# A change to a kernel

A Trainium2 kernel in raw Bass. Each change is traced through the code before it is run; then its result is given, and at the end why.

## The inputs

From the reference program:

~~~python
D_MODEL = 1024
BATCH = 1
SEQ = 512
DEPTH = 2
GRID_W = 64
CTX_LEN = 256
N_EVEN = (DEPTH + 1) // 2
N_ODD = DEPTH // 2
N_MOD = 6
ATT_WIDTH = D_MODEL // 2
HY_WIDTH = D_MODEL - ATT_WIDTH
ATT_V_DIM = 128
ATT_HEADS = ATT_WIDTH // ATT_V_DIM
ATT_QK_DIM = ATT_V_DIM // 2
Q_COLS = ATT_HEADS * 2 * ATT_QK_DIM
K_COLS = ATT_HEADS * 2 * ATT_QK_DIM
V_COLS = ATT_HEADS * ATT_V_DIM
KV_START = Q_COLS
HY_START = Q_COLS + K_COLS + V_COLS
HY_COLS = 3 * HY_WIDTH
IN_COLS = HY_START + HY_COLS
Q_BLOCK = 128
ROPE_BASE = 10000.0
HY_POS_EMB = 33
HY_FILTER_HIDDEN = 64
HY_SHORT_CONV = 3
HY_DECAY_TARGET = 1e-2
HY_FAST_DECAY_PCT = 0.3
HY_SLOW_DECAY_PCT = 1.5
HY_FILTER_STD = 0.005
POOL_WINDOWS = (2, 4, 8, 16)
POOL_GROUPS = len(POOL_WINDOWS)
POOL_GROUP_DIM = D_MODEL // POOL_GROUPS
D_FF = 4 * D_MODEL
NORM_EPS = 1e-6
SUBLN_EPS = 1e-5
LRU_WIDTH = D_MODEL
LRU_BLOCKS = 8
LRU_BLOCK_W = LRU_WIDTH // LRU_BLOCKS
CONV_W = 4
LRU_C = 8.0
MLA_HEADS = 8
QK_NOPE = 128
QK_ROPE = 64
def setup_inputs(seed=0):
    out = dict(first_inputs(seed))
    for name, value in second_inputs(seed + 1).items():
        if name != "x":
            out[name + "_2"] = value
    return out
def setup_inputs(seed=0):
    import zlib
    import numpy as np
    out = dict(_drawn_inputs(seed))
    spreads = {}
    factors = {'norm1_g': 3.292,
     'mix_b_out': 6.543,
     'lam_q1': 7.462,
     'lam_k1': 3.005,
     'lam_q2': 8.0,
     'lam_k2': 6.724,
     'subln_g': 5.003,
     'hy_conv_b': 8.0,
     'hy_pos_b1': 8.0,
     'hy_freq1': 8.0,
     'hy_pos_b2': 7.807,
     'hy_freq2': 8.0,
     'pool_scale': 4.847,
     'conv_b_2': 4.994,
     'lru_ba_2': 47.095,
     'lru_bx_2': 21.934,
     'q_norm_g_2': 8.0,
     'kv_norm_g_2': 8.0,
     'final_norm_g_2': 26.456}
    for name, (base, spread) in spreads.items():
        noise = np.random.default_rng([zlib.crc32(name.encode()), seed]).standard_normal(out[name].shape)
        drawn = base * np.exp(spread * noise) if base else spread * noise
        out[name] = jnp.asarray(drawn.astype(out[name].dtype))
    for name, factor in factors.items():
        out[name] = (out[name] * factor).astype(out[name].dtype)
    return out
~~~

## The kernel

This version passes the check below. Parts that the changes do not touch are left out, as marked.

~~~python
import math
import numpy as np
import concourse.bass as bass
from concourse import mybir
D, T, C = 1024, 512, 256
P = 128
KD = D // P
FF = 4 * D
F2 = -(-8 * D // (3 * 256)) * 256
SLOT = 2048
RING = 3
ADA_COLS = 384
# ... lines 13 to 15 left out
MODS_N = 6 * D // P
# ... lines 17 to 22 left out
POOL = (2, 4, 8, 16)
PAD = max(POOL) // 2
POOL_COLS = P - 2 * PAD
POOL_N = -(-T // POOL_COLS)
def pool_from(i):
    return min(max(POOL_COLS * i - PAD, 0), T - P)
# ... lines 29 to 67 left out
def make_stages():
    stages, slot, evac, staged, taken = [], 0, 0, 0, 0
    for i, s in enumerate(_STAGES):
        st = Stage(i, *s)
        st.slot0, st.evac0, st.staged0, st.taken0 = slot, evac, staged, taken
# ... lines 73 to 79 left out
    for (i, s), count in zip(late, (1, 1, 3, 3, 5, 5, 3, 3, 3, 2, 1)):
# ... lines 81 to 83 left out
    for n, first in enumerate((5, 9, 18)):
        section = [(st, s) for st in stages[first:first + 4] for s in range(st.slots)][1:-1]
        for i, (st, s) in enumerate(section):
            at, to = (MODS_N * j // len(section) for j in (i, i + 1))
# ... lines 88 to 91 left out
        self.index, self.st, self.g0 = index, st, st.slot0
# ... lines 93 to 96 left out
        self.sem = ctx.enter_context(nc.semaphore(name))
        self.step, self.raised, self.seen = step, 0, {}
    def next(self, me, n=1):
        self.seen[me.name] = self.seen.get(me.name, 0) + n
        return self.seen[me.name] * self.step
# ... lines 102 to 104 left out
        self.done = Signal(nc, ctx, f"{name}_done")
    def count(self, ins, sig):
        sig.raised += 1
        self.last = (sig, sig.raised)
        return ins
    def own(self):
        sig, n = self.last
        return sig.sem, n * sig.step
def build(nc, a, out):
# ... lines 114 to 118 left out
    with ctx:
        base0 = (nc.sbuf_base + 31) // 32 * 32
        total = (nc.sbuf_bytes_remaining - 64) // 4
        ctx.enter_context(nc.sbuf_tensor("slab", [P, total], f32))
        cursor = [base0]
        def place(name, shape, dt=f32, at=None):
            size = 4 * int(np.prod(shape[1:]))
            where = cursor[0] if at is None else at
            if at is None:
                cursor[0] += (size + 31) // 32 * 32
                assert cursor[0] <= base0 + 4 * total, (name, cursor[0])
            return nc.alloc_sbuf_tensor_at(name, list(shape), dt, offset=where)
        h = place("residual", [P, KD, T])
        first_at = cursor[0]
        first_home = place("first_rows", [P, CTX_ADA_N, ADA_COLS])
        xh = place("x_hi", [P, KD, T], f32r, at=first_at)
        taps_sum = place("taps_sum", [P, 4, T], at=first_at + 4 * 4 * T)
        cursor[0] = first_at + 4 * KD * T
# ... lines 137 to 142 stand in the diff
        wh_at = cursor[0]
        wh = place("w_hi", [P, RING, SLOT], f32r)
        ring_f = place("ring_f32", [P, RING, 4, T], at=wh_at)
        small_at = cursor[0]
        small = place("small", [P, 8, T])
        big_at = cursor[0]
        big = place("big", [P, 32, T])
        ada_at = cursor[0]
        ada_w = place("ada_w", [P, 2, D])
        cond_row = place("cond_row", [P, D])
        extra = place("extra", [P, 6, T], at=ada_at)
        staging = place("staging", [P, 2, T])
        rstd = place("rstd", [P, T])
        sq = place("squares", [P, 2, T])
        t1 = place("t1", [P, T])
        ones = place("ones", [P, P])
# ... lines 159 to 163 left out
        mods = place("mods", [P, 2, 48])
# ... lines 165 to 167 left out
        gain = place("gain", [P, 8])
        gainc = place("gain_ctx", [P, 8])
        decay4 = place("lru_decay", [P, 16])
        cols = place("cols", [P, 32])
# ... lines 172 to 182 left out
        lamp, eps6, eps5, lame, neglam, postg = (cols[:, 0:2], cols[:, 2:3], cols[:, 3:4], cols[:, 4:6],
# ... lines 184 to 188 left out
        ps = ctx.enter_context(nc.psum_tensor("psum", [P, 8, T], f32))
        def B(i, n=T):
            return ps[:, i, 0:n]
# ... lines 192 to 194 left out
        def S(name, step=1):
            if name not in signals:
                signals[name] = Signal(nc, ctx, name, step)
            return signals[name]
        def L(name):
            return S(name, 16)
# ... lines 201 to 203 left out
        taken, hid_hi_ready = S("taken"), S("hid_hi_ready")
        slot_done = S("slot_done")
# ... lines 206 to 220 left out
        mixed, mlp1, mlp2 = stages[0:5], stages[5:9], stages[9:13]
        apart = (0, 1, mixed[4].slot0, mixed[4].slot0 + 1)
        hybrid = [stages[13:22], stages[22:31]]
        sites = [Site(n, *x) for n, x in enumerate((
# ... lines 225 to 231 left out
        sum_added = S("sum_added")
# ... lines 233 to 274 left out
        def fill_of(n):
            return uses1[2 * n:2 * n + 2] if 2 * n < len(uses1) else (None, None)
        for n, (hd, q) in enumerate(steps1):
            for name in (*fill_of(n), ("osum", hd - 1) if hd and q == 1 else None):
                if name:
                    fill_at[name] = len(fill_at) + 1
        fill_at["osum", HEADS1 - 1] = len(fill_at) + 1
# ... lines 282 to 288 stand in the diff
            me = engines["sync"]
            me.e = eng
            def load(dst, src, sig):
                me.count(eng.dma_start(dst, src).then_inc(L(sig).sem, 16), L(sig))
            def load_first_ada(n):
                b = n % ADA_DEEP
                if n >= ADA_DEEP:
# ... lines 296 to 298 left out
            def load_slot(st, s):
                g = st.slot0 + s
                if g >= RING:
                    eng.wait_ge(slot_done.sem, g - RING + 1)
                eng.dma_start(raw[:, g % RING, 0:st.floats], a["w%d" % st.index][s]).then_inc(w_loaded[g % RING].sem, 16)
            def load_stage(st, first=0):
                for s in range(first, st.slots):
                    load_slot(st, s)
            load(vec[:], a["vec"], "vec_loaded")
# ... lines 308 to 336 left out
            load(dft_in, a["dft_in"].rearrange("(k p) f -> p k f", p=P), "dft_loaded")
            eng.wait_ge(slot_done.sem, hy.slot0 + 6)
            load(dft_back, a["dft_back"].rearrange("k p t -> p k t"), "dft_back_loaded")
            eng.wait_ge(staging_used.sem, out1.staged0)
            for r in range(2):
                load(filter_w[64 * r:64 * r + 64], a["pos_w3"].rearrange("p (a n) -> p a n", a=2), "filter_w_loaded")
            eng.wait_ge(S("taps_used").sem, 4)
            load_slot(out1, 0)
            eng.wait_ge(S("fill_out").sem, fill_at["k", 1, 1, 1])
            load_slot(out1, 1)
            eng.wait_ge(S("conv_out").sem, 4)
            load(cond_row[:], a["c_row"], "row_loaded")
            load_stage(out1, 2)
            load_slot(mlp1[0], 0)
            load_slot(mlp1[0], 1)
            load_slot(mlp1[0], 2)
            load_slot(mlp1[0], 3)
            load(small[:, 4, :].bitcast(i32), a["pos2"], "pos2_loaded")
            load_stage(mlp1[0], 4)
            load_stage(mlp1[1])
# ... lines 357 to 367 stand in the diff
                load_stage(st, 2 if st is mlp2[0] else 0)
            for l in range(2):
                load_slot(hybrid[l][0], 0)
                load_slot(hybrid[l][0], 1)
                load_slot(hybrid[l][0], 2)
                load(small[:, 0:4, :], a["lru_w"][l].rearrange("p (a n) -> p a n", a=4), "lru_loaded")
                for st in hybrid[l][:4]:
                    load_stage(st, 3 if st is hybrid[l][0] else 0)
                load_slot(hybrid[l][4], 0)
                load_slot(hybrid[l][4], 1)
                for pair in range(HEADS2 // 2):
                    if pair:
                        eng.wait_ge(S("proj_out").sem, 9 * (4 * l + pair))
                    load(w_q, a["w_uq"][l, pair].rearrange("k p n -> p k n"), "proj_loaded")
                    load(w_k, a["w_ukv"][l, pair, :, 0:256], "proj_loaded")
                    load(w_v, a["w_ukv"][l, pair, :, 256:512], "proj_loaded")
                load_stage(hybrid[l][4], 2)
                if l == 0:
                    eng.wait_ge(S("values2").sem, HEADS2)
                    load(cond_row[:], a["c2_row"], "row_loaded")
# ... lines 388 to 392 left out
            eng.wait_ge(L("stored").sem, 16 * (KD))
# ... lines 394 to 424 left out
        def _(eng):
            me = engines["tensor"]
            me.e = eng
            mm = nc.tensor.matmul
# ... lines 429 to 470 left out
            def first_ada(n):
                eng.wait_ge(first_loaded[n % ADA_DEEP].sem, 32 * (n // ADA_DEEP + 1))
                for kk in range(KD):
                    q, at = 32 * (kk % 4), kk % 4 * ADA_COLS
# ... lines 475 to 483 left out
            def row_sums(site=None):
                eng.wait_ge(sum_added.sem, sum_added.next(me, 2 * (KD - 1) if site is merged else KD - 1))
                if site is merged:
                    mm(B(6), ones[:], t1[:], start=True, stop=False)
                    mm(B(6), eps_ones[:], first_sum, start=False, stop=True)
                    ins = mm(B(5), ones[:], first_sum, start=True, stop=True)
                else:
                    ins = mm(B(6), ones[:], t1[:], start=True, stop=True)
                me.count(ins.then_inc(S("ssq_ready").sem, 1), S("ssq_ready"))
# ... lines 493 to 516 left out
            def first_sum_of(n):
                eng.wait_ge(S("sq_summed").sem, 1 if n == T else 2)
                mm(B(6 if n == T else 7, n), ones[:], first_norms[n][0], start=True, stop=True).then_inc(S("first_summed").sem, 1)
            eng.wait_ge(S("consts_ready").sem, S("consts_ready").next(me))
            me.count(mm(ps[:, 6, 0:2], ones[0:64, :], lamp[0:64, :], start=True, stop=True).then_inc(S("lam_sums").sem, 1), S("lam_sums"))
# ... lines 522 to 543 left out
            eng.wait_ge(L("ident_loaded").sem, L("ident_loaded").next(me))
# ... lines 545 to 554 left out
            def fill_free():
                eng.wait_ge(S("fill_read").sem, S("fill_out").raised)
# ... lines 557 to 563 left out
            def filter_layer(n):
                fill_free()
                if n == 0:
                    eng.wait_ge(L("filter_loaded").sem, L("filter_loaded").next(me, 4))
# ... lines 568 to 577 left out
            def taps(t, half):
                fill_free()
                if t == 0 and half == 0:
                    eng.wait_ge(L("filter_w_loaded").sem, L("filter_w_loaded").next(me, 2))
# ... lines 582 to 584 left out
            def spectrum(of, part, f, odd):
                fill_free()
                if of == "u":
                    if (part, f, odd) == (0, 0, 0):
                        eng.wait_ge(L("dft_loaded").sem, L("dft_loaded").next(me))
# ... lines 590 to 593 left out
                at = 256 * part + f * P
# ... lines 595 to 606 left out
            def back(j):
                if j == 0:
                    eng.wait_ge(S("product_ready").sem, 2)
                    eng.wait_ge(L("dft_back_loaded").sem, L("dft_back_loaded").next(me))
                    eng.wait_ge(S("exp1").sem, 2 * len(steps1))
                    eng.wait_ge(S("turned1").sem, len(steps1))
                for odd in range(2):
                    at = slice(256 * odd, 256 * odd + 256)
# ... lines 615 to 625 left out
            for n, (hd, q) in enumerate(steps1):
# ... lines 627 to 637 left out
                for j in range(KEYS1 // P):
                    ins = nc.tensor.transpose(ps[:, 4 + j // 4, (j % 4) * P:(j % 4 + 1) * P],
                                              rows1(n)[:, j * P:(j + 1) * P], ident[:])
                me.count(ins.then_inc(S("turns1").sem, 1), S("turns1"))
                fill(fill_of(n)[1])
                if hd and q == 1:
                    osum1()
            values1(HEADS1 - 1)
            back(0)
            osum1()
            for j in range(1, 4):
# ... lines 649 to 671 stand in the diff
                    ins = mm(ps[:, 5 + n % 2, to], pool_z[:, i, n * P:(n + 1) * P], pool_band[:, g, i, 0:to.stop - to.start],
# ... lines 673 to 678 stand in the diff
                pool_window(2 * g)
                pool_window(2 * g + 1)
            mlp(mlp2)
            for l in range(2):
                products(hybrid[l][0], xh, xl)
                eng.wait_ge(L("lru_loaded").sem, L("lru_loaded").next(me))
                gates = [(st, s) for st in hybrid[l][1:4] for s in range(st.slots)]
                for n, (st, s) in enumerate(gates):
                    if n < KD:
                        t, bank = n, 4 + 2 * (n % 2)
# ... lines 689 to 691 left out
                        mm(B(bank), LRU_W[:, t, :], big[:, t, :], start=True, stop=True)
                        mm(B(bank + 1), LRU_W[:, 8 + t, :], big[:, t, :], start=True, stop=True).then_inc(S("gates_out").sem, 1)
                    if n == KD:
                        eng.wait_ge(S("latents_squared").sem, l + 1)
                        for k in range(2):
                            mm(B(4), ones[:], sq[:, k, :], start=k == 0, stop=k == 1)
                        mm(B(5), ones[:], latent2, start=True, stop=True).then_inc(S("latents_summed").sem, 1)
# ... lines 699 to 702 left out
                def proj2(pair, o):
                    if o == 0:
                        eng.wait_ge(L("proj_loaded").sem, L("proj_loaded").next(me, 3))
# ... lines 706 to 718 left out
                def scores2(i):
# ... lines 720 to 729 left out
                    mm(ps[:, 2 + n % 3, q * P:keys], ident_b, causal_b, start=False, stop=True).then_inc(S("scores2").sem, 1)
# ... lines 731 to 766 left out
        def _(eng):
# ... lines 768 to 770 left out
            def first_squares(tiles, n, at, loaded):
                for k, x in enumerate(tiles):
                    if k in loaded:
                        eng.wait_ge(L(loaded[k]).sem, 16)
                    if k >= 3 or at and k:
                        eng.wait_ge(S("sq_added").sem, at + k - 2 if k >= 3 else at)
                    act(sq[:, k % 2, 0:n] if k else first_norms[n][0], x, ACT.Square).then_inc(S("sq_ready").sem, 1)
            def first_scale(n, bank, i):
                eng.wait_ge(S("first_summed").sem, i)
                act(first_norms[n][1], B(bank, n), ACT.Sqrt, bias=eps6, scale=1.0 / D).then_inc(S("first_rooted").sem, 1)
            def row_copy(n):
                eng.wait_ge(ada_cols.sem, n + 1)
                act(first_rows[:, n, :], ps[:, n, 0:ADA_COLS], ACT.Copy).then_inc(ada_used.sem, 1)
            def norm_his(outs, tiles):
                for o, x in zip(outs, tiles):
                    eng.wait_ge(S("y_ready").sem, S("y_ready").next(me))
                    me.count(act(o, x, ACT.Copy).then_inc(S("hi_ready").sem, 1), S("hi_ready"))
                    eng.wait_ge(*me.own())
            def row_sigmoid(n):
                eng.wait_ge(L("row_loaded").sem, 16 * n)
# ... lines 791 to 797 stand in the diff
                        eng.wait_ge(sum_added.sem, before + 2 * m - 2)
                    act(sq[:, 0, :] if m else first_sum, h[:, m, :], ACT.Square)
                    act(sq[:, 1, :] if m else t1[:], h[:, m, :], ACT.Square,
                        scale=V("final_g", m)).then_inc(part_squared.sem, 1)
                else:
                    if m >= 3:
                        eng.wait_ge(sum_added.sem, before + m - 2)
# ... lines 805 to 810 stand in the diff
                eng.wait_ge(S("root_used").sem, S("root_ready").raised)
                eng.wait_ge(S("ssq_ready").sem, S("ssq_ready").next(me))
                me.count(act(rstd[:], B(6), ACT.Sqrt, bias=eps12[:] if site is merged else eps6,
                             scale=1.0 / D).then_inc(S("root_ready").sem, 1), S("root_ready"))
                if site is merged:
                    act(first_root, B(5), ACT.Sqrt, bias=eps6, scale=1.0 / D).then_inc(S("first_root").sem, 1)
            def scaled_his(site):
                root(site)
                split_hi(site.g0 + 2)
                shift = mods[:, site.buf, site.col:site.col + KD]
                for k in range(KD):
# ... lines 822 to 828 left out
                    me.count(act(xh[:, k, :], sq[:, k % 2, :], ACT.Identity, bias=shift[:, k:k + 1]).then_inc(S("hi_ready").sem, 1), S("hi_ready"))
                    eng.wait_ge(*me.own())
                eng.wait_ge(scaled.sem, 2 * site.index + 2)
            def split_hi(g):
# ... lines 833 to 835 left out
                act(wh[:, r, 0:st.floats], raw[:, r, 0:st.floats], ACT.Copy).then_inc(w_hi_ready.sem, 1)
# ... lines 837 to 853 left out
            def lru_in(s, o, r, dst):
                if s == 0:
                    return act(dst, sq[:, o, :], ACT.Identity, bias=shift_out[:, o:o + 1])
                return act(dst, B(2 * r + o), ACT.Copy)
            def angle_sine(st, s):
                if st is mlp1[1] and s in (2, 4):
                    eng.wait_ge(S("angles2").sem, S("angles2").next(me))
                    at = small[:, 5 if s == 2 else 6, :]
                    me.count(act(at, at, ACT.Sin).then_inc(S("sines2").sem, 1), S("sines2"))
            def mlp(section, site=None):
                for st in section:
                    if st is section[-1]:
                        ready_root()
                    for s in range(st.slots):
                        g, r = st.slot0 + s, (st.slot0 + s) % 2
                        split_ahead(st, s)
# ... lines 870 to 876 stand in the diff
                            for o in range(2):
                                q = st.staged0 + 2 * s + o
                                eng.wait_ge(staging_used.sem, q - 1)
                                if g in site_of:
                                    ins = act(staging[:, q % 2, :], sq[:, o, :], ACT.Relu, bias=shift_out[:, o:o + 1])
                                else:
                                    ins = act(staging[:, q % 2, :], B(2 * r + o), ACT.Relu)
# ... lines 884 to 886 left out
                        elif st.name == "gateup":
                            if g in site_of:
                                ins = act(staging[:, s % 2, :], sq[:, 0, :], ACT.Silu, bias=shift_out[:, 0:1])
# ... lines 890 to 894 left out
                            act(hid_h[:, s, :], t1[:], ACT.Copy).then_inc(hid_hi_ready.sem, 1)
            eng.wait_ge(L("vec_loaded").sem, L("vec_loaded").next(me))
# ... lines 897 to 901 left out
            me.count(act(sp[:, 0, :], sp[:, 1, :], ACT.Exp, scale=-1.0).then_inc(S("sp_exp").sem, 1), S("sp_exp"))
            eng.wait_ge(*me.own())
            eng.wait_ge(S("lam_sums").sem, S("lam_sums").next(me))
            me.count(act(lame, ps[:, 6, 0:2], ACT.Exp).then_inc(S("lam_exp").sem, 1), S("lam_exp"))
# ... lines 906 to 921 left out
            ident_f = ACT.Identity
            stage(mixed[0], lambda s, o, r, dst: act(dst, B(2 * r + o), ident_f, bias=q_bias[:, 2 * s + o:2 * s + o + 1],
                                                     scale=64 ** -0.5))
            stage(mixed[1], lambda s, o, r, dst: act(
                dst[:, 0:T if o < 2 else C], B(2 * r + o) if o < 2 else B(4 + 2 * r + o - 2, C), ident_f,
                bias=V("mix_b_in", 4 + 2 * s + o % 2)))
# ... lines 928 to 949 left out
            def oroot1(hd):
                eng.wait_ge(S("fill_out").sem, fill_at["osum", hd])
                eng.wait_ge(S("root_used").sem, S("root_ready").raised)
                me.count(act(rstd[:], B(7), ACT.Sqrt, bias=eps5, scale=1.0 / P).then_inc(S("fill_read").sem, 1), S("fill_read"))
                eng.wait_ge(S("fill_read").sem, fill_at["osum", hd])
                me.count(act(warm[:], eps5, ACT.Copy).then_inc(S("root_ready").sem, 1), S("root_ready"))
                eng.wait_ge(*me.own())
            def fill(use):
# ... lines 958 to 971 left out
                act(dst, B(7), ACT.Copy).then_inc(S("fill_read").sem, 1)
# ... lines 973 to 977 left out
            for j in range(4):
                eng.wait_ge(S("u_turns").sem, j + 1)
                act(u_cols[:, :, j * P:(j + 1) * P], B(4 + j).rearrange("p (t n) -> p t n", n=P), ACT.Copy).then_inc(S("u_turned").sem, 1)
            for n, (hd, q) in enumerate(steps1):
# ... lines 982 to 986 left out
                me.count(act(small[:, 0:6, q * P:(q + 1) * P],
                                        ps[:, 4:6, :].rearrange("p a t -> p (a t)")[:, 0:KEYS1].rearrange("p (j t) -> p j t", t=P),
                                        ACT.Copy).then_inc(S("turned1").sem, 1), S("turned1"))
# ... lines 990 to 1004 left out
            bias_out = V("mix_b_out", 0, 8)
            row_sigmoid(2)
            ready_root()
            for s in range(mixed[4].slots):
                evacuate(mixed[4], s, lambda s, o, r, dst: act(dst, B(2 * r + o), ident_f, bias=bias_out[:, 2 * s + o:2 * s + o + 1]))
                for m in (2 * s, 2 * s + 1):
                    eng.wait_ge(staging_used.sem, mixed[4].staged0 + m + 1)
# ... lines 1012 to 1034 stand in the diff
                scaled_his(sites[2 + 2 * l])
                stage(hybrid[l][0], lru_in)
                def lru_gates(t):
                    n, bank = KD * l + t, 4 + 2 * (t % 2)
                    eng.wait_ge(S("gates_out").sem, n + 1)
                    if t >= 2:
                        eng.wait_ge(S("tanh_used").sem, n - 1)
                        eng.wait_ge(S("in_gate_used").sem, n - 1)
                    if t == 1:
                        eng.wait_ge(staging_used.sem, hybrid[l][0].staged0 + KD)
                    me.count(act(tanh_of[t % 2], B(bank), ACT.Sigmoid, bias=V("ba%d" % l, t)).then_inc(me.done.sem, 1), me.done)
                    act(big[:, 29 + t % 2, :], B(bank + 1), ACT.Sigmoid, bias=V("bx%d" % l, t)).then_inc(S("gates_read").sem, 1)
                    eng.wait_ge(*me.own())
                    act(tanh_of[t % 2], tanh_of[t % 2], ACT.Tanh, scale=decay4[:, n:n + 1]).then_inc(S("tanh_ready").sem, 1)
                def lru_root(t):
                    eng.wait_ge(S("m2_ready").sem, KD * l + t + 1)
                    act(extra[:, 1 + t % 2, :], extra[:, 1 + t % 2, :], ACT.Sqrt, scale=-1.0).then_inc(S("m_ready").sem, 1)
# ... lines 1052 to 1056 left out
                def latent_roots():
                    eng.wait_ge(S("latents_summed").sem, l + 1)
                    eng.wait_ge(S("root_used").sem, S("root_ready").raised)
                    act(rstd[:], B(4), ACT.Sqrt, bias=eps6, scale=0.5 / P)
                    act(latent2, B(5), ACT.Sqrt, bias=eps6, scale=1.0 / P).then_inc(S("latent_roots").sem, 1)
# ... lines 1062 to 1079 left out
                def proj_take(pair, o):
# ... lines 1081 to 1087 left out
                    act(dst, B(count % 2, T if o < 5 else 256), ACT.Copy,
                        scale=192 ** -0.5 if o < 3 else 1.0).then_inc(S("proj_evacuated").sem, 1)
# ... lines 1090 to 1100 left out
                for i in range(steps2):
# ... lines 1102 to 1108 left out
                    act(extra[:, 0:q + 1, q * P:(q + 1) * P],
                        B(5 + n % 2, (q + 1) * P).rearrange("p (j t) -> p j t", t=P), ACT.Copy).then_inc(S("turned2").sem, 1)
# ... lines 1111 to 1122 left out
        def _(eng):
# ... lines 1124 to 1126 left out
            def inverse_root(n=T):
                eng.wait_ge(S("root_ready").sem, S("root_ready").next(me))
                me.count(v.reciprocal(rstd[:, 0:n], rstd[:, 0:n]).then_inc(me.done.sem, 1), me.done)
                eng.wait_ge(*me.own())
            def summed(tiles, n):
# ... lines 1132 to 1137 left out
                me.count(v.tensor_copy(cols[:, 10:11], cols[:, 30:31]).then_inc(S("sq_summed").sem, 1), S("sq_summed"))
            def normed(tiles, n, outs):
                r = first_norms[n][1]
                eng.wait_ge(S("first_rooted").sem, 1 if n == T else 2)
                me.count(v.reciprocal(r, r).then_inc(me.done.sem, 1), me.done)
# ... lines 1143 to 1171 left out
            def part_sum(m, site=None):
                eng.wait_ge(part_squared.sem, part_squared.next(me))
                if m and site is merged:
                    me.count(v.tensor_tensor(first_sum, first_sum, sq[:, 0, :], ALU.add).then_inc(sum_added.sem, 1), sum_added)
                    eng.wait_ge(*me.own())
                    me.count(v.tensor_tensor(t1[:], t1[:], sq[:, 1, :], ALU.add).then_inc(sum_added.sem, 1), sum_added)
                    eng.wait_ge(*me.own())
                elif m:
                    me.count(v.tensor_tensor(t1[:], t1[:], sq[:, m % 2, :], ALU.add).then_inc(sum_added.sem, 1), sum_added)
# ... lines 1181 to 1200 left out
            def scale_tiles(site):
# ... lines 1202 to 1204 left out
                me.count(v.tensor_copy(shift_out[:], ps[:, 4, 0:2]).then_inc(me.done.sem, 1), me.done)
# ... lines 1206 to 1208 left out
                for o in range(2):
                    me.count(v.tensor_tensor(sq[:, o, :], B(2 * (site.g0 % 2) + o), rstd[:], ALU.mult).then_inc(scaled.sem, 1), scaled)
                    eng.wait_ge(*me.own())
                root_free()
            def root_free():
                me.count(v.tensor_copy(cols[:, 31:32], cols[:, 30:31]).then_inc(S("root_used").sem, 1), S("root_used"))
                eng.wait_ge(*me.own())
# ... lines 1216 to 1220 left out
            def rope(dst, src, cos, sin, free=None):
                me.count(v.stream_shuffle(t1[:], src, [(j + 16) % 32 for j in range(32)]).then_inc(me.done.sem, 1), me.done)
# ... lines 1223 to 1225 left out
                me.count(v.tensor_tensor(t1[:], t1[:], sin, ALU.mult).then_inc(me.done.sem, 1), me.done)
# ... lines 1227 to 1273 left out
            def modulation(st, s):
                for layer, m, n in st.ada.get(s, []):
                    if layer >= 2 and m == 0:
                        eng.wait_ge(L("row_loaded").sem, 16 * (layer + 1))
                    at_n, loaded, nth = ada_place(n)
                    eng.wait_ge(loaded.sem, 16 * nth)
                    me.count(v.tensor_tensor_reduce(at_n, at_n, cond_row[:], 1.0, V("ada_b%d" % layer, m),
                                                    ALU.mult, ALU.add, mods[:, layer % 2, m:m + 1]).then_inc(ada_read.sem, 1), ada_read)
                    eng.wait_ge(*me.own())
            def rotary2(st, s):
                if st is mlp1[1] and s == 1:
                    eng.wait_ge(L("pos2_loaded").sem, L("pos2_loaded").next(me))
# ... lines 1286 to 1291 left out
                    me.count(reduce_angle(small[:, 5, :], sq[:, 0, :], 0.25, t1[:]).then_inc(S("angles2").sem, 1), S("angles2"))
                    eng.wait_ge(*me.own())
                if st is mlp1[1] and s == 3:
                    me.count(reduce_angle(small[:, 6, :], sq[:, 0, :], 0, t1[:]).then_inc(S("angles2").sem, 1), S("angles2"))
# ... lines 1296 to 1300 left out
            def mlp(section, gate, next_gain, site=None):
                buf, col = gate
                for st in section:
                    if st is section[-1]:
                        next_gain()
                    for s in range(st.slots):
                        g, r = st.slot0 + s, (st.slot0 + s) % 2
                        split_ahead(st, s)
                        if st.name == "up":
                            for o in range(2):
                                q, k = st.staged0 + 2 * s + o, 2 * s + o
                                eng.wait_ge(evacuated.sem, st.evac0 + 2 * s + o + 1)
                                used(v.tensor_tensor(t1[:], staging[:, q % 2, :], staging[:, q % 2, :], ALU.mult), q, wait=True)
                                eng.wait_ge(hid_hi_ready.sem, hid_hi_ready.next(me))
                                me.count(v.tensor_tensor(hid_l[:, k, :], t1[:], hid_h[:, k, :].bitcast(f32), ALU.subtract).then_inc(x_ready.sem, 1), x_ready)
                                eng.wait_ge(*me.own())
                        elif st.name == "gateup":
                            eng.wait_ge(evacuated.sem, st.evac0 + s + 1)
                            if g in site_of:
                                ins = v.scalar_tensor_tensor(t1[:], sq[:, 1, :], shift_out[:, 1:2], staging[:, s % 2, :],
                                                             ALU.add, ALU.mult)
                            else:
                                ins = v.tensor_tensor(t1[:], B(2 * r + 1), staging[:, s % 2, :], ALU.mult)
# ... lines 1324 to 1326 left out
                            me.count(v.tensor_tensor(hid_l[:, s, :], t1[:], hid_h[:, s, :].bitcast(f32), ALU.subtract).then_inc(x_ready.sem, 1), x_ready)
                            eng.wait_ge(*me.own())
                        else:
                            eng.wait_ge(slot_done.sem, g + 1)
                            me.count(v.scalar_tensor_tensor(h[:, s, :], B(2 * r), mods[:, buf, col + s:col + s + 1], h[:, s, :],
                                                            ALU.mult, ALU.add).then_inc(taken.sem, 1), taken)
                            eng.wait_ge(*me.own())
                            if st is section[-1]:
# ... lines 1335 to 1340 stand in the diff
                    for o in range(2):
                        m = 2 * s + o
                        staged(st, s, o, lambda x, q: used(
                            v.scalar_tensor_tensor(h[:, m, :], x, mods[:, buf, col + m:col + m + 1], h[:, m, :],
                                                   ALU.mult, ALU.add), q))
                    for o in range(2):
                        part_sum(2 * s + o, site)
# ... lines 1348 to 1364 left out
            def gains(dst, scale, g=None):
                if g is None:
                    me.count(v.tensor_scalar(dst, scale, 1.0, None, ALU.add).then_inc(me.done.sem, 1), me.done)
                    eng.wait_ge(*me.own())
                else:
                    me.count(v.scalar_tensor_tensor(dst, scale, 1.0, g, ALU.add, ALU.mult).then_inc(me.done.sem, 1), me.done)
# ... lines 1371 to 1373 left out
            me.count(v.memset(ones[:], 1.0).then_inc(me.done.sem, 1), me.done)
            eng.wait_ge(*me.own())
            me.count(v.memset(ps[:, 0:CTX_ADA_N, 0:ADA_COLS], 0.0).then_inc(me.done.sem, 1), me.done)
            eng.wait_ge(*me.own())
            me.count(v.memset(eps6, 1e-6).then_inc(me.done.sem, 1), me.done)
            eng.wait_ge(*me.own())
            me.count(v.memset(cols[:, 30:31], 0.0).then_inc(me.done.sem, 1), me.done)
# ... lines 1381 to 1387 left out
            eng.wait_ge(L("vec_loaded").sem, L("vec_loaded").next(me))
# ... lines 1389 to 1405 left out
            me.count(v.reciprocal(s, s).then_inc(me.done.sem, 1), me.done)
# ... lines 1407 to 1446 left out
            me.count(v.tensor_tensor(mods[:, 0, 0:3 * CTX_ADA_N], turned[:, :, 0], V("ada_b0", 0, 3 * CTX_ADA_N), ALU.add).then_inc(me.done.sem, 1), me.done)
# ... lines 1448 to 1455 left out
            eng.wait_ge(L("rope1_loaded").sem, L("rope1_loaded").next(me))
            eng.wait_ge(L("vbias_loaded").sem, L("vbias_loaded").next(me))
# ... lines 1458 to 1476 left out
            def max1(n, parts=(0, 1)):
                for c in parts:
                    at = 2 * (n % 2) + c
# ... lines 1480 to 1483 left out
            for s in range(6):
                for o in range(2):
# ... lines 1486 to 1489 left out
                    def conv(x, q):
# ... lines 1491 to 1496 left out
                        if j >= 8:
                            me.count(v.tensor_tensor(big[:, 12 + j, :], big[:, 12 + j, :], t1[:], ALU.mult).then_inc(me.done.sem, 1), me.done)
# ... lines 1499 to 1501 left out
            me.count(v.tensor_copy(cols[:, 29:30], cols[:, 30:31]).then_inc(S("proj1_ready").sem, 1), S("proj1_ready"))
            eng.wait_ge(*me.own())
            def combine1(n):
                at = 2 * (n % 2)
                eng.wait_ge(S("exp1").sem, S("exp1").next(me, 2))
                me.count(v.reciprocal(rsum[:, at:at + 2], sums[:, at:at + 2]).then_inc(me.done.sem, 1), me.done)
                eng.wait_ge(*me.own())
                me.count(v.tensor_tensor(rsum[:, at + 1:at + 2], rsum[:, at + 1:at + 2], neglam, ALU.mult).then_inc(me.done.sem, 1), me.done)
                eng.wait_ge(*me.own())
                me.count(v.tensor_scalar(rows1(n), rows1(n), rsum[:, at:at + 1], None, ALU.mult).then_inc(me.done.sem, 1), me.done)
# ... lines 1512 to 1515 left out
            def head1(hd):
                me.count(v.scalar_tensor_tensor(t1[:], B(6), postg, rstd[:], ALU.mult, ALU.mult).then_inc(S("root_used").sem, 1), S("root_used"))
                eng.wait_ge(*me.own())
                me.count(v.tensor_copy(xh[:, hd, :], t1[:]).then_inc(S("head1").sem, 1), S("head1"))
                eng.wait_ge(*me.own())
                me.count(v.tensor_tensor(xl[:, hd, :], t1[:], xh[:, hd, :].bitcast(f32), ALU.subtract).then_inc(x_ready.sem, 1), x_ready)
# ... lines 1522 to 1530 left out
            def tap_rows(t, half):
                eng.wait_ge(S("fill_out").sem, fill_at["tap", t, half])
                if t == 0 and half == 0:
                    eng.wait_ge(L("decay_loaded").sem, L("decay_loaded").next(me))
# ... lines 1535 to 1537 left out
                if half:
                    if t == 0:
                        me.count(v.memset(t1[0:1, :], 0.0).then_inc(me.done.sem, 1), me.done)
                        eng.wait_ge(*me.own())
                    me.count(v.tensor_tensor(taps_sum[:, t, :], sq[:, 1, :], t1[:], ALU.add).then_inc(me.done.sem, 1), me.done)
                    me.count(v.tensor_tensor(taps_diff[:, t, :], sq[:, 1, :], t1[:], ALU.subtract).then_inc(S("taps_used").sem, 1), S("taps_used"))
# ... lines 1544 to 1552 left out
            def product(f, mirror):
# ... lines 1554 to 1556 left out
                me.count(v.tensor_tensor(t1[:], us, ks, ALU.mult).then_inc(me.done.sem, 1), me.done)
# ... lines 1558 to 1564 left out
                me.count(v.tensor_tensor(ur, ur, t1[:], ALU.subtract).then_inc(me.done.sem, 1), me.done)
# ... lines 1566 to 1602 left out
            def long_conv(j):
                eng.wait_ge(S("conv_out").sem, S("conv_out").next(me))
                long_out = B(2 + j).rearrange("p (two i) -> p i two", two=2)
                me.count(v.scalar_tensor_tensor(in_time(t1[:]), in_time(big[:, 20 + j, :]), V("hy_bias", j), long_out, ALU.mult, ALU.add).then_inc(me.done.sem, 1), me.done)
                eng.wait_ge(*me.own())
                me.count(v.tensor_tensor(t1[:], t1[:], big[:, 16 + j, :], ALU.mult).then_inc(me.done.sem, 1), me.done)
# ... lines 1609 to 1617 left out
            gains(gain[:, :], mods[:, 0, 32:40], V("norm2_g0", 0, 8))
            row_silu(2)
            eng.wait_ge(L("ident_loaded").sem, 16)
            eng.wait_ge(L("causal_loaded").sem, 16)
# ... lines 1622 to 1624 left out
            eng.wait_ge(*me.own())
            add_out(mixed[4], (0, 16), sites[0])
            scale_tiles(sites[0])
            def pool_gains():
                eng.wait_ge(ada_read.sem, LATE_N + 16)
                gains(gain[:, :], mods[:, 1, 8:16], V("norm1_g1", 0, 8))
            mlp(mlp1, (0, 40), pool_gains)
# ... lines 1632 to 1650 stand in the diff
                eng.wait_ge(ada_read.sem, LATE_N + MODS_N + 16)
                gains(gain[:, :], mods[:, 0, 8:16], V("final_g", 0, 8))
            def last_gains():
                pass
            mlp(mlp2, (1, 40), merged_gains, merged)
            for l in range(2):
                eng.wait_ge(ada_read.sem, LATE_N + (2 + l) * MODS_N)
                scale_tiles(sites[2 + 2 * l])
                for s in range(4):
                    for o in range(2):
                        j = 2 * s + o
                        dst = big[:, j, :]
                        def conv4(x, q):
# ... lines 1664 to 1671 left out
                            me.count(v.tensor_copy(cols[:, 28:29], cols[:, 30:31]).then_inc(S("conv_ready").sem, 1), S("conv_ready"))
# ... lines 1673 to 1675 left out
                def lru_a(t):
                    eng.wait_ge(S("tanh_ready").sem, KD * l + t + 1)
                    r = tanh_of[t % 2]
                    me.count(v.tensor_scalar(t1[:], r, 1.0, None, ALU.add).then_inc(me.done.sem, 1), me.done)
                    eng.wait_ge(*me.own())
                    me.count(v.reciprocal(t1[:], t1[:]).then_inc(me.done.sem, 1), me.done)
                    eng.wait_ge(*me.own())
                    me.count(v.scalar_tensor_tensor(extra[:, 3, :], r, 2.0, t1[:], ALU.mult, ALU.mult).then_inc(S("tanh_used").sem, 1), S("tanh_used"))
# ... lines 1684 to 1709 left out
                me.count(v.reciprocal(rstd[:], rstd[:]).then_inc(me.done.sem, 1), me.done)
                eng.wait_ge(*me.own())
                for k in range(2):
                    me.count(v.scalar_tensor_tensor(big[:, 24 + k, :], big[:, 24 + k, :], V("qg%d" % l, k), rstd[:], ALU.mult, ALU.mult).then_inc(me.done.sem, 1), me.done)
                    eng.wait_ge(*me.own())
                me.count(v.reciprocal(latent2, latent2).then_inc(me.done.sem, 1), me.done)
# ... lines 1716 to 1733 left out
                def weights2(n):
                    q, c = n % 4, n % 3
                    eng.wait_ge(S("exp2").sem, n + 1)
                    me.count(v.reciprocal(rsum[:, c:c + 1], sums[:, c:c + 1]).then_inc(me.done.sem, 1), me.done)
# ... lines 1738 to 1741 left out
                def head2(hd):
                    eng.wait_ge(S("values2").sem, HEADS2 * l + hd + 1)
                    me.count(v.tensor_tensor(t1[:], B(7), big[:, 8 + hd, :], ALU.mult).then_inc(S("head2").sem, 1), S("head2"))
                    eng.wait_ge(*me.own())
                    me.count(v.tensor_tensor(t1[:], t1[:], big[:, hd, :], ALU.add).then_inc(me.done.sem, 1), me.done)
# ... lines 1747 to 1765 left out
                if l == 0:
                    eng.wait_ge(S("first_root").sem, 1)
                    me.count(v.reciprocal(first_root, first_root).then_inc(me.done.sem, 1), me.done)
# ... lines 1769 to 1839 left out
        both = np.stack([gate.reshape(D, F2 // P, P), up.reshape(D, F2 // P, P)], 2).reshape(D, 2 * F2)
# ... lines 1841 to 1881 left out
        .reshape(2, P, 384) for q in range(4)]) for n in range(2)]))
# ... lines 1883 to 1898 left out
~~~

## The check

Each version is built for the chip and then run in the instruction-level simulator with its race detector on. The run must end, and the outputs must be finite and agree with the reference within bounds. A version can fail by a data race, a semaphore race, a deadlock, NaN or inf, wrong values, a read of memory that it has not written, or a refusal by the build. The simulator fills memory that was never written with NaN and refuses most reads of bytes that still belong to an earlier tile.

## Change 1, to the kernel above

~~~diff
--- before.py
+++ after.py
@@ -137,6 +137,9 @@
         xz_at = cursor[0]
         xz = place("x_mod", [P, KD, T])
         xl = place("x_lo", [P, KD, T], f32r, at=xz_at)
+        pool_x = place("pool_x", [P, KD, T], at=first_at)
+        pool_w = place("pool_w", [P, 4, T], at=xz_at + 4 * 4 * T)
+        pool_acc = place("pool_acc", [P, 2, T], at=xz_at)
         raw_at = cursor[0]
         raw = place("w_raw", [P, RING, SLOT])
         wl = place("w_lo", [P, RING, SLOT], f32r, at=raw_at)
@@ -282,7 +285,9 @@
         pool_band = small[:, 0:5, :].rearrange("p a t -> p (a t)")[:, 0:len(POOL) * POOL_N * POOL_COLS]
         pool_band = pool_band.rearrange("p (g i n) -> p g i n", g=len(POOL), i=POOL_N)
         pool_z = big[:, 16:26, :].rearrange("p a t -> p (a t)").rearrange("p (i n) -> p i n", i=POOL_N)
-        pool_banks = ((0, 1, 2), (3, 4, 7))
+        pool_banks = ((1, 3, 4), (0, 2, 7))
+        pool_shift = big[:, 26:28, :].rearrange("p a t -> p (a t)")
+        pool_roots = cols[:, 16:16 + POOL_N]
         block = ctx.enter_context(nc.Block())
         @block.sync
         def _(eng):
@@ -357,11 +362,13 @@
             eng.wait_ge(S("angles2").sem, 1)
             load(small[:, 0:5, :].rearrange("p a t -> p (a t)")[:, 0:len(POOL) * POOL_N * POOL_COLS], a["pool_band"], "pool_loaded")
             load_stage(mlp1[2])
-            load_stage(mlp1[3])
+            for s in range(4):
+                load_slot(mlp1[3], s)
+            load(pool_w[:], a["pool_w"].rearrange("p (a n) -> p a n", a=4), "pool_w_loaded")
+            load_stage(mlp1[3], 4)
             load_slot(mlp2[0], 0)
             load_slot(mlp2[0], 1)
             eng.wait_ge(slot_done.sem, stages[9].slot0)
-            load(big[:, 12:16, :], a["pool_w"].rearrange("p (a n) -> p a n", a=4), "pool_loaded")
             eng.wait_ge(ada_read.sem, LATE_N + MODS_N)
             load(cond_row[:], a["c2_row"], "row_loaded")
             for st in mlp2:
@@ -649,23 +656,31 @@
                 back(j)
             products(mixed[4], xh, xl)
             mlp(mlp1)
-            row_sums()
-            eng.wait_ge(L("pool_loaded").sem, L("pool_loaded").next(me, 2))
+            eng.wait_ge(L("pool_loaded").sem, L("pool_loaded").next(me))
+            eng.wait_ge(L("pool_w_loaded").sem, L("pool_w_loaded").next(me))
+            eng.wait_ge(S("pool_accs").sem, len(POOL))
+            for j in range(2):
+                mm(B(5 + j), ones[:], pool_acc[:, j, :], start=True, stop=True).then_inc(S("pool_shift_out").sem, 1)
             def pool_mix(g):
-                eng.wait_ge(S("pool_shifted").sem, 2 * g + 2)
+                eng.wait_ge(S("pool_raw").sem, 2 * g + 2)
                 if g >= 2:
-                    eng.wait_ge(S("pool_turned").sem, 3 * (g - 1))
+                    eng.wait_ge(S("pool_turned").sem, POOL_N * (g - 1))
                 for i in range(POOL_N):
                     for k in range(2):
-                        at = (2 * g + k) * 256
                         ins = mm(ps[:, pool_banks[g % 2][i // 2], i % 2 * 256:i % 2 * 256 + 256],
-                                 big[:, 2 * g + k, pool_from(i):pool_from(i) + P], big[:, 12 + at // T, at % T:at % T + 256],
+                                 pool_x[:, 2 * g + k, pool_from(i):pool_from(i) + P], pool_w[:, g, k * 256:k * 256 + 256],
                                  start=k == 0, stop=k == 1)
                     if i % 2 == 1 or i == POOL_N - 1:
                         ins.then_inc(S("pool_mixed").sem, 1)
+            def pool_sums():
+                eng.wait_ge(sum_added.sem, sum_added.next(me, KD - 1))
+                eng.wait_ge(S("pool_shift_read").sem, 2)
+                for i in range(POOL_N):
+                    ins = mm(ps[:, 5, i:i + 1], t1[:, pool_from(i):pool_from(i) + P], ones[:, 0:1], start=True, stop=True)
+                me.count(ins.then_inc(S("ssq_ready").sem, 1), S("ssq_ready"))
             def pool_window(n):
                 g = n // 2
-                eng.wait_ge(S("pool_turned").sem, 3 * (g + 1))
+                eng.wait_ge(S("pool_turned").sem, POOL_N * (g + 1))
                 eng.wait_ge(S("pool_used").sem, max(0, n - 1))
                 for i in range(POOL_N):
                     to = pool_cols(i)
@@ -673,6 +688,7 @@
                              start=True, stop=True)
                 me.count(ins.then_inc(S("pool_out").sem, 1), S("pool_out"))
             pool_mix(0)
+            pool_sums()
             for g in range(len(POOL)):
                 if g + 1 < len(POOL):
                     pool_mix(g + 1)
@@ -791,7 +807,7 @@
                 act(ada_w[:, 0, :], cond_row[:], ACT.Sigmoid).then_inc(S("row_sigmoid").sem, 1)
             def ready_root():
                 act(warm[:], eps12[:], ACT.Sqrt)
-            def tile_part(m, site=None):
+            def tile_part(m, site=None, to_pool=False):
                 before = sum_added.seen.get("scalar", 0)
                 if site is merged:
                     if m:
@@ -805,6 +821,8 @@
                     act(sq[:, m % 2, :] if m else t1[:], h[:, m, :], ACT.Square).then_inc(part_squared.sem, 1)
                 if site:
                     act(unscaled(site)[0][:, m, :], h[:, m, :], ACT.Copy, scale=gain[:, m:m + 1]).then_inc(part_hi.sem, 1)
+                if to_pool:
+                    act(pool_x[:, m, :], h[:, m, :], ACT.Copy, scale=gain[:, m:m + 1]).then_inc(S("pool_raw").sem, 1)
                 if m == KD - 1:
                     sum_added.next(me, 2 * (KD - 1) if site is merged else KD - 1)
             def root(site=None):
@@ -870,7 +888,7 @@
                         angle_sine(st, s)
                         if st is section[-1]:
                             eng.wait_ge(taken.sem, st.taken0 + s + 1)
-                            tile_part(s, site)
+                            tile_part(s, site, section is mlp1)
                         elif st.name == "up":
                             if g not in site_of:
                                 eng.wait_ge(slot_done.sem, g + 1)
@@ -1012,23 +1030,15 @@
                     tile_part(m, sites[0])
             scaled_his(sites[0])
             mlp(mlp1)
-            root()
-            for k in range(KD):
-                eng.wait_ge(S("pool_scaled").sem, k + 1)
-                act(big[:, k, :], big[:, k, :], ident_f, bias=mods[:, 1, k:k + 1]).then_inc(S("pool_shifted").sem, 1)
-            def pool_turn(g):
-                for j, bank in enumerate(pool_banks[g % 2]):
-                    eng.wait_ge(S("pool_mixed").sem, 3 * g + j + 1)
-                    n = min(2, POOL_N - 2 * j)
-                    act(pool_z[:, 2 * j:2 * j + n, g * 256:(g + 1) * 256], B(bank, n * 256).rearrange("p (i n) -> p i n", n=256),
-                        ACT.Copy).then_inc(S("pool_turned").sem, 1)
-            pool_turn(0)
-            for g in range(len(POOL)):
-                if g + 1 < len(POOL):
-                    pool_turn(g + 1)
-                for n in (2 * g, 2 * g + 1):
-                    eng.wait_ge(S("pool_used").sem, n + 1)
-                    tile_part(n, sites[1])
+            for j in range(2):
+                eng.wait_ge(S("pool_shift_out").sem, j + 1)
+                act(big[:, 26 + j, :], B(5 + j), ACT.Copy).then_inc(S("pool_shift_read").sem, 1)
+            eng.wait_ge(S("root_used").sem, S("root_ready").raised)
+            eng.wait_ge(S("ssq_ready").sem, S("ssq_ready").next(me))
+            me.count(act(pool_roots, ps[:, 5, 0:POOL_N], ACT.Sqrt, bias=eps6, scale=1.0 / D).then_inc(S("root_ready").sem, 1), S("root_ready"))
+            for n in range(KD):
+                eng.wait_ge(S("pool_used").sem, n + 1)
+                tile_part(n, sites[1])
             scaled_his(sites[1])
             mlp(mlp2, merged)
             for l in range(2):
@@ -1335,6 +1345,16 @@
                                 part_sum(s, site)
                         rotary2(st, s)
                         modulation(st, s)
+                        if st is mlp1[3] and 3 <= s < 3 + len(POOL):
+                            pool_shifts(s - 3)
+            def pool_shifts(g):
+                eng.wait_ge(L("pool_w_loaded").sem, 16)
+                acc = pool_acc[:, g // 2, g % 2 * 256:g % 2 * 256 + 256]
+                me.count(v.tensor_scalar(acc, pool_w[:, g, 0:256], mods[:, 1, 2 * g:2 * g + 1], None, ALU.mult).then_inc(me.done.sem, 1), me.done)
+                eng.wait_ge(*me.own())
+                me.count(v.scalar_tensor_tensor(acc, pool_w[:, g, 256:512], mods[:, 1, 2 * g + 1:2 * g + 2], acc,
+                                                ALU.mult, ALU.add).then_inc(S("pool_accs").sem, 1), S("pool_accs"))
+                eng.wait_ge(*me.own())
             def add_out(st, gate, site):
                 buf, col = gate
                 for s in range(st.slots):
@@ -1632,19 +1652,30 @@
             eng.wait_ge(ada_read.sem, LATE_N + MODS_N)
             me.count(v.tensor_tensor(gainc[:], mods[:, 1, 16:24], V("pool_scale", 0, 8), ALU.mult).then_inc(me.done.sem, 1), me.done)
             eng.wait_ge(*me.own())
-            inverse_root()
-            for k in range(KD):
-                me.count(v.scalar_tensor_tensor(big[:, k, :], h[:, k, :], gain[:, k:k + 1], rstd[:], ALU.mult, ALU.mult).then_inc(S("pool_scaled").sem, 1), S("pool_scaled"))
-            eng.wait_ge(*me.own())
-            root_free()
+            eng.wait_ge(S("pool_raw").sem, KD)
             gains(gain[:, :], mods[:, 1, 32:40], V("norm2_g1", 0, 8))
+            eng.wait_ge(S("root_ready").sem, S("root_ready").next(me))
+            me.count(v.reciprocal(pool_roots, pool_roots).then_inc(me.done.sem, 1), me.done)
+            eng.wait_ge(*me.own())
+            eng.wait_ge(S("pool_shift_read").sem, 2)
+            def pool_turn(g):
+                for i in range(POOL_N):
+                    eng.wait_ge(S("pool_mixed").sem, 3 * g + i // 2 + 1)
+                    at = slice(i % 2 * 256, i % 2 * 256 + 256)
+                    me.count(v.scalar_tensor_tensor(pool_z[:, i, g * 256:(g + 1) * 256], ps[:, pool_banks[g % 2][i // 2], at],
+                                                    cols[:, 16 + i:17 + i], pool_shift[:, g * 256:(g + 1) * 256],
+                                                    ALU.mult, ALU.add).then_inc(S("pool_turned").sem, 1), S("pool_turned"))
+            pool_turn(0)
             for n in range(KD):
+                if n % 2 == 0 and n // 2 + 1 < len(POOL):
+                    pool_turn(n // 2 + 1)
                 eng.wait_ge(S("pool_out").sem, S("pool_out").next(me))
                 me.count(v.scalar_tensor_tensor(h[:, n, :], B(5 + n % 2), gainc[:, n:n + 1], h[:, n, :],
                                                              ALU.mult, ALU.add).then_inc(S("pool_used").sem, 1), S("pool_used"))
                 eng.wait_ge(*me.own())
                 if n:
                     part_sum(n - 1, sites[1])
+            root_free()
             part_sum(KD - 1, sites[1])
             scale_tiles(sites[1])
             def merged_gains():
~~~

### Trace

1. The hunks in order.
 - Placement: `pool_x` over `xh`; `pool_w` over `xl` tiles 4-7; `pool_acc` over `xl` tiles 0-1. No cursor growth.
 - `pool_banks` becomes (1,3,4),(0,2,7); `pool_shift` = big 26-27; `pool_roots` = cols 16-20.
 - Sync: `pool_w` loads after slot 3 of `mlp1[3]`, on its own semaphore; the old `big[:, 12:16]` load goes.
 - Tensor: `row_sums()` is replaced by shift matmuls (banks 5, 6) and `pool_sums` (bank 5); `pool_mix` reads `pool_x`/`pool_w`.
 - Scalar: `tile_part(..., to_pool)` writes `pool_x`; the old root, shift and turn code becomes two copies and a Sqrt over 5 columns.
 - Vector: `pool_shifts` in `mlp1[3]`; `pool_turn` moves here; `inverse_root` goes, `root_free` moves later.

2. Constants. T=512, PAD=8, POOL_COLS=112, so POOL_N=5, and `pool_from` gives 0, 104, 216, 328, 384. A `mlp1[3]` slot produces one tile of `h`, so 8 slots; `3 <= s < 7` yields g=0..3.

3. Algebra. Before: W^T(h·gain·r + shift). After: r·W^T(h·gain) + W^T·shift. `pool_mix` output has tokens on partitions, so r must be a per-partition column. `pool_sums` uses `t1[:, pool_from(i):...]` as stationary and `ones[:, 0:1]` as moving, giving [128 tokens, 1] in column i, with the same token windows. The old weight index (2g+k)*256 maps to tile g, column k*256, which is the new `pool_w[:, g, k*256:...]`. The shift columns `mods[:, 1, 2*g]` and `2*g+1` match the old bias `mods[:, 1, k:k+1]`. The ones matmul sums partitions and broadcasts; column g*256 of `pool_shift` is group g. Values agree.

4. Does `pool_x` overwrite `xh` while it is still read? Scalar at slot s waits `taken.sem, st.taken0 + s + 1`; vector raises that after `slot_done.sem, g + 1`. The Trainium skill says matmuls complete in program order, so earlier up-stage reads of `xh` have finished. `gain` is set by `pool_gains` on vector before slot 0's `taken`, so that read is ordered too.

5. Does the `pool_w` DMA hit live `xl`? `load_slot(mlp1[3], 3)` waits `slot_done >= slot0 + 3 - 3 + 1 = slot0 + 1`, so the first down slot, and thus all of `mlp1[2]`, is done. `pool_acc` is written at s=3, after slot0+4. Both close. Vector waits 16 on `pool_w_loaded`; tensor waits 16 through `next`. `pool_loaded` now has one DMA and `next(me)` without a 2.

6. Can that load block? Slots 0-3 are issued before it and it waits on nothing vector does at s=3. Slots 4-7 follow. No cycle.

7. Are `mods[:, 1, 0:8]` ready at s=3? `pool_gains` waits `ada_read >= LATE_N + 16` at the stage's start, and vector produced them with own waits. The second `acc` instruction follows `eng.wait_ge(*me.own())`, so its in-place read is ordered.

8. Banks at the start. The shift matmuls wait `pool_accs` 4 and write 5 and 6; the printed down-stage reads use B(0) and B(2). `pool_mix(0)` uses 1, 3, 4, clear of vector's possible late reads of B(0)/B(2). `pool_mix(1)` uses 0, 2, 7 and waits only `pool_raw` 4: could vector still be reading B(2) for slot 7? `pool_sums()` stands between, waiting for KD-1=7 additions; the last addition needs the square of tile 7, made after `taken` for slot 7. That closes it.

9. Bank 5 reuse. `pool_sums` waits `pool_shift_read` 2, so scalar's copies of 5 and 6 are done. Scalar's Sqrt waits `ssq_ready`. `pool_window(0)` rewrites bank 5 after `pool_turned` 5, which vector raises after its `root_ready` wait, hence after the Sqrt. `pool_window(1)` in bank 6 follows the same wait. Five `start=True` columns in one bank clear bits, not data, and nothing accumulates across them.

10. The turn loop. Vector waits `3*g + i//2 + 1`: g=0 gives 1,1,2,2,3; g=3 gives 10..12. Tensor: `pool_mix(2)` waits 5, freeing 1,3,4; `pool_mix(3)` waits 10, freeing 0,2,7. Windows wait 5(g+1): 5, 10, 15, 20.
 Trips: n=0 runs turn(1), needing mix(1), which has no turn wait. n=2 runs turn(2), needing mix(2) after window(1), whose `pool_used` bound is 0. n=4 runs turn(3) after window(3), which needs `pool_used` 2, already raised. n=6,7 run no turn. No deadlock.

11. Legality. `scalar_tensor_tensor` takes one PSUM tensor plus an SBUF tensor, with a pointer scalar in SBUF; one PSUM tensor input is allowed. The matmul operands are in SBUF. The one-column fp32 output is a 4-byte write by TensorE.

12. The removed waits. The old chain protected `gain` through `pool_scaled`; now `pool_raw` KD precedes the rewrite, and also protects `h` against the pool update. Scalar's first `t1` rewrite at `tile_part(0, sites[1])` follows `pool_used` 1, hence window(0), hence `pool_sums` in tensor order. `root_free` fires once per `root_ready`; scalar's next wait on `root_used` comes after `tile_part(7)`, which does not need it.

13. Aliases at the end. `unscaled(sites[1])` is left out, so its buffer is unseen. If it is `xh`/`xl`, tile n is written after window(n), which follows `pool_mix(n//2)`, so `pool_x` tile n is finished; `xl` tile 4 onward comes after mix(3). If it includes big 26-27, `pool_shift` would be at risk; the lines cannot tell. Big 26-27 are written by scalar after `pool_shift_out`, later in tensor order than every down matmul, so old hidden data is finished.

14. Cols 16-20: the printed names take 0-5, 10 and 28-31, while the rest of the split is left out. The semaphore count grows by three net (five new names, two gone); the total is not visible.

15. Forecast. No printed line shows a race, a wrong count or a cycle. The riskiest new access is `pool_mix(1)` writing banks 0 and 2 after the down stage, closed by `sum_added.next(me, KD - 1)` in `pool_sums`. What remains is the unseen layout of `cols` and `unscaled`. A pass is expected.

Verdict before the run: it passes the check (chance of passing: 85 in 100).

### Result

The version passed the check. It also gave the right result on a Trainium2 chip.

## Why change 1 passed

A near version failed with a data race:

~~~text
PsumBankConflict: PSUM bank conflict (core 0): PE WRITE(psum) and the earlier DVE READ(psum) both use PSUM bank 2, partitions 0-31, and nothing orders them: the earlier instruction is DVE instruction #779 and engine PE is only synchronized with DVE instructions through #777.
[cut]
~~~

From that version to this one:

~~~diff
--- before.py
+++ after.py
@@ -286,5 +286,5 @@
         pool_band = pool_band.rearrange("p (g i n) -> p g i n", g=len(POOL), i=POOL_N)
         pool_z = big[:, 16:26, :].rearrange("p a t -> p (a t)").rearrange("p (i n) -> p i n", i=POOL_N)
-        pool_banks = ((0, 1, 2), (3, 4, 7))
+        pool_banks = ((1, 3, 4), (0, 2, 7))
         pool_shift = big[:, 26:28, :].rearrange("p a t -> p (a t)")
         pool_roots = cols[:, 16:16 + POOL_N]
~~~

The easiest place to break is the start of the pool mix, while the last down slot of `mlp1[3]` may still be in use. Vector reads `B(2 * r)`, bank 0 or 2, to update `h`. Tensor begins after `pool_accs` reaches 4, raised at s=6, and `pool_mix(0)` adds only `pool_raw` 2. Neither orders it after slot 7's read.

With `pool_banks = ((0, 1, 2), (3, 4, 7))`, `pool_mix(0)` wrote bank 2 at i=4. The message gives a PE write to bank 2 against DVE read #779, with PE synchronized only through #777. Likely #779 is slot 7's update of `h`, and the last known sync is the `pool_accs` raise; the message does not name the source lines.

The kept line, `pool_banks = ((1, 3, 4), (0, 2, 7))`, moves banks 0 and 2 to `pool_mix(1)`. That runs after `pool_sums()`, whose `eng.wait_ge(sum_added.sem, sum_added.next(me, KD - 1))` needs the addition of tile 7. That addition needs the square of tile 7, which scalar takes after `taken` for slot 7.

The deciding rule comes from the message and the Trainium skill's PSUM page: two engines must not use one bank and quadrant unordered.

The trace in hindsight. Step 8 decided it: it placed `pool_mix(0)` on banks 1, 3 and 4 and closed banks 0 and 2 for `pool_mix(1)` through the 7 additions that `pool_sums()` waits for. The near version's message bears out that bank 2 was the danger. 

Steps 13 and 14 rested on left-out lines: the buffer of `unscaled(sites[1])`, the rest of `cols` and the semaphore total. The pass shows that the build accepts the count and that the detector found no race over these buffers. The chip run gave the right result.

To carry over. When a producer moves ahead of a wait, such as `pool_mix(0)` placed before `pool_sums()`, check each PSUM bank it writes against the last readers that its remaining waits do not cover, including the final slot of the previous stage.
